# A change to a kernel

A Trainium2 kernel in raw Bass. Each change is traced through the code before it is run; then its result is given, and at the end why.

## The inputs

From the reference program:

~~~python
D_MODEL = 1024
BATCH = 1
SEQ = 128
DEPTH = 1
DEC_BATCH = 1
DEC_SEQ = 512
PAST_LEN = 128
GRID_W = 64
N_HEADS = 8
N_KV_HEADS = 2
GROUP = N_HEADS // N_KV_HEADS
HEAD_DIM = 64
ATTN_WIDTH = N_HEADS * HEAD_DIM
KV_WIDTH = N_KV_HEADS * HEAD_DIM
WINDOW = 128
BLOCK = 128
ROPE_THETA = 10000.0
AXIS_DIM = HEAD_DIM // 2
AXIS_FREQS = AXIS_DIM // 2
CONV_CH = D_MODEL - ATTN_WIDTH
CONV_K = 31
CONV_PAD = CONV_K // 2
IN_WIDTH = ATTN_WIDTH + 2 * KV_WIDTH + 2 * CONV_CH
MIX_WIDTH = ATTN_WIDTH + CONV_CH
N_KEYS = 128
N_EXPERTS = N_KEYS * N_KEYS
PEER_HEADS = 8
PEER_QDIM = 256
PEER_HALF = PEER_QDIM // 2
PEER_TOPK = 16
PEER_TOKEN_BLOCK = 128
EPS = 1e-6
kernel_name = "hybrid_dit_swa_conformer_peer_step"
_drawn_inputs = setup_inputs
def setup_inputs(seed: int = 0) -> dict:
    key = jax.random.key(seed)
    ks = jax.random.split(key, 24)
    f = jnp.float32
    n = lambda k, shape, s: jax.random.normal(k, shape, f) * s
    return {
        "x_prompt": n(ks[0], (BATCH, SEQ, D_MODEL), 1.0),
        "x_sample": n(ks[1], (DEC_BATCH, DEC_SEQ, D_MODEL), 1.0),
        "cache_k": n(ks[2], (DEC_BATCH, DEPTH, PAST_LEN, N_KV_HEADS, HEAD_DIM), 1.0),
        "cache_v": n(ks[3], (DEC_BATCH, DEPTH, PAST_LEN, N_KV_HEADS, HEAD_DIM), 1.0),
        "c": n(ks[4], (DEC_BATCH, D_MODEL), 1.0),
        "c_ctx": n(ks[5], (D_MODEL,), 1.0),
        "norm1": 1.0 + n(ks[6], (DEPTH, D_MODEL), 0.01),
        "norm2": 1.0 + n(ks[7], (DEPTH, D_MODEL), 0.01),
        "w_ada": n(ks[8], (DEPTH, D_MODEL, 6 * D_MODEL), 0.5 * D_MODEL ** -0.5),
        "b_ada": n(ks[9], (DEPTH, 6 * D_MODEL), 0.02),
        "w_in": n(ks[10], (DEPTH, D_MODEL, IN_WIDTH), D_MODEL ** -0.5),
        "w_out": n(ks[11], (DEPTH, MIX_WIDTH, D_MODEL), MIX_WIDTH ** -0.5),
        "q_norm": 1.0 + n(ks[12], (DEPTH, HEAD_DIM), 0.01),
        "k_norm": 1.0 + n(ks[13], (DEPTH, HEAD_DIM), 0.01),
        "attn_sink": n(ks[14], (DEPTH, N_HEADS), 0.5),
        "conv_dw": n(ks[15], (DEPTH, CONV_K, CONV_CH), CONV_K ** -0.5),
        "conv_dw_b": n(ks[16], (DEPTH, CONV_CH), 0.02),
        "conv_ln_g": 1.0 + n(ks[17], (DEPTH, CONV_CH), 0.01),
        "conv_ln_b": n(ks[18], (DEPTH, CONV_CH), 0.02),
        "conv_pw": n(ks[19], (DEPTH, CONV_CH, CONV_CH), CONV_CH ** -0.5),
        "peer_wq": n(ks[20], (DEPTH, D_MODEL, PEER_HEADS * PEER_QDIM), D_MODEL ** -0.5),
        "peer_keys": n(ks[21], (DEPTH, PEER_HEADS, 2, N_KEYS, PEER_HALF), PEER_HALF ** -0.5),
        "peer_u": n(ks[22], (DEPTH, N_EXPERTS, D_MODEL), D_MODEL ** -0.5),
        "peer_v": n(ks[23], (DEPTH, N_EXPERTS, D_MODEL), 1.0),
    }
def setup_inputs(seed=0):
    import zlib
    import numpy as np
    out = dict(_drawn_inputs(seed))
    spreads = {}
    factors = {'cache_k': 3.197,
     'cache_v': 11.356,
     'norm1': 5.718,
     'norm2': 11.131,
     'q_norm': 8.0,
     'k_norm': 5.518,
     'attn_sink': 8.0,
     'conv_dw_b': 4.348,
     'conv_ln_g': 36.58,
     'conv_ln_b': 17.754}
    for name, (base, spread) in spreads.items():
        noise = np.random.default_rng([zlib.crc32(name.encode()), seed]).standard_normal(out[name].shape)
        drawn = base * np.exp(spread * noise) if base else spread * noise
        out[name] = __import__('jax').numpy.asarray(drawn.astype(out[name].dtype))
    for name, factor in factors.items():
        out[name] = (out[name] * factor).astype(out[name].dtype)
    return out
~~~

## The kernel

This version passes the check below. Parts that the changes do not touch are left out, as marked.

~~~python
from contextlib import ExitStack
import concourse.bass as bass
from concourse import mybir
F32 = mybir.dt.float32
F32R = mybir.dt.float32r
BF16 = mybir.dt.bfloat16
U32 = mybir.dt.uint32
ACT = mybir.ActivationFunctionType
ALU = mybir.AluOpType
AX_X = mybir.AxisListType.X
P = 128
D = 1024
DC = D // P
T_L, T_P = 512, 128
N = T_L + T_P
TILES = N // P
TP = TILES - 1
ORDER = (4, 3, 2, 1, 0)
N_GATHER = 2
N_DENSE = TILES - N_GATHER
ND = N_DENSE * P
HEADS, KV, HD = 8, 2, 64
QC = HEADS * HD // P
QK = QC + 1
CC = 4
TAPS, PAD = 31, 15
NY = T_L + PAD + T_P
YP = T_L + PAD
PH = 8
SB = 2 * PH
TOP = 16
SLOTS = PH * TOP
KEYS = 128
EPS = 1e-6
SCALE = HD ** -0.5
MASKED = -1e30
RUNS = [(0, 1, 16), (1, 1, 8), (2, 1, 5), (3, 1, 4), (4, 1, 3), (5, 3, 2), (8, 8, 1)]
CAND = sum(n * w for _, n, w in RUNS)
RING = 4
N_ADA1, N_IN, N_G1, N_PW, N_OUT, N_ADA2, N_WQ, N_G2 = 16, 14, 8, 4, 8, 16, 16, 8
S_ADA1, S_IN, S_G1, S_PW, S_OUT, S_ADA2, S_WQ, S_G2, S_END = 0, 16, 30, 38, 42, 50, 66, 82, 90
V_NORM1, V_NORM2, V_BADA, V_COND, V_QG, V_KG, V_CW, V_CB, V_LG, V_LB, V_SINK = 0, 8, 16, 64, 80, 81, 82, 206, 210, 214, 218
V_END = V_SINK + HEADS
C_ID, C_ROT, C_MASK, C_IOTA, C_SUM, C_SPREAD, C_COS, C_SIN, C_END = 0, 128, 256, 896, 1024, 1074, 1714, 2226, 2738
M_SH1, M_SC1, M_G1, M_SH2, M_SC2, M_G2 = (8 * i for i in range(6))
GSTEPS = SLOTS // 16
SEARCH_STEPS = 5 * SB + 2 * len(RUNS) + 8 * PH + 8
GR = 4
GB = 16
JB = 8
STEPS = KEYS // JB
TG = 32
NG = ND // TG
QUAD = 4
# ... lines 55 to 67 left out
UNITS = attention_units()
def build(nc, x_in, wblk, vecs, consts, kctx, vctx, keys, table, ublk, y_out, o_k, o_v):
    ctx = ExitStack()
    with ctx:
        def sb(name, shape, dt=F32):
            return ctx.enter_context(nc.sbuf_tensor(name, shape, dt))
        def sem(name):
            return ctx.enter_context(nc.semaphore(name))
        x = sb("x", [P, DC, N])
        vec = sb("vec", [P, V_END])
        con = sb("con", [P, C_END])
        ones = sb("ones", [P, P])
        mod = sb("mod", [P, 48, 2])
        gain = sb("gain", [P, 2, 2, DC])
        scond = sb("scond", [P, DC, 2])
# ... lines 83 to 101 left out
        def view(c0, *shape):
            n = 1
            for k in shape:
                n *= k
            flat = slab[:, c0:c0 + n]
            names = "abcd"[:len(shape)]
            if len(shape) == 1:
                return flat
            return flat.rearrange(f"p ({' '.join(names)}) -> p {' '.join(names)}", **dict(zip(names, shape)))
        h = view(0, DC, N)
        ring = view(5120, RING, DC, P)
        keyT = view(9216, SB, P)
        z = view(11264, QK, N)
        GLW = PAD + T_L + PAD + T_P + PAD
        gl = view(14464, CC, GLW)
# ... lines 117 to 121 left out
        rb = view(33776, NY)
        rq = view(34432, N)
        kc = view(35072, P)
        vc = view(35200, P)
        zsq = view(14464, QK, N)
        ga, gg = view(19824, CC, 512), view(23920, CC, 512)
        gap, ggp = view(21872, CC, P), view(25968, CC, P)
        rope = view(17204, 2, 2, 512)
        q = view(11264, SB, N)
        scr = view(28016, SB, P)
        hit = view(28016, 2, TOP, CAND)
# ... lines 133 to 148 left out
        g_dram = nc.dram_tensor("g_dram", [NG, P, KEYS * TG], F32).ap()
        psum = ctx.enter_context(nc.psum_tensor("psum", [P, 8, 512], F32))
        def bank(b, n=1):
            return psum[:, b:b + n, :].rearrange("p a n -> p (a n)")
        ld_vec = sem("ld_vec"); ld_x = sem("ld_x"); ld_con = sem("ld_con"); ones_set = sem("ones_set"); cond_set = sem("cond_set")
        mod_set = sem("mod_set"); blk_done = sem("blk_done"); squares = sem("squares"); sums = sem("sums"); sums_read = sem("sums_read")
        inverse = sem("inverse"); root = sem("root"); scaled = sem("scaled"); h_ready = sem("h_ready"); lin_act = sem("lin_act")
        lin_dve = sem("lin_dve"); spread = sem("spread"); znorm = sem("znorm"); rot_done = sem("rot_done"); rot_read = sem("rot_read")
        qk_ready = sem("qk_ready"); sc_done = sem("sc_done"); sc_read = sem("sc_read"); mx_ready = sem("mx_ready"); ex_done = sem("ex_done")
        p_ready = sem("p_ready"); tp_done = sem("tp_done"); tp_read = sem("tp_read"); pv_done = sem("pv_done"); attn_ready = sem("attn_ready")
        conv_step = sem("conv_step"); centred = sem("centred"); yscaled = sem("yscaled"); y_ready = sem("y_ready"); sk_done = sem("sk_done")
# ... lines 160 to 167 left out
        ring_in = [sem(f"ring_in{i}") for i in range(RING)]
# ... lines 169 to 171 left out
        def V(col, n=1):
            return vec[:, col:col + n]
        ident = con[:, C_ID:C_ID + P]
        lin, stat = (bank(0, 2), bank(2, 2)), bank(4, 2)
# ... lines 176 to 183 left out
        def _(sp):
            def load(blk, n):
                def one(j, i=None):
                    at = blk + j
                    src = wblk[at] if i is None else wblk[bass.ds(i * RING + at, 1)].rearrange("a p c n -> (a p) c n")
                    sp.wait_ge(blk_done, at - RING + 1 if i is None else i * RING + (at - RING + 1))
                    sp.dma_start(ring[:, at % RING], src).then_inc(ring_in[at % RING], 16)
                whole = n // RING
                with sp.Fori(0, whole) as i:
                    for j in range(RING):
                        one(j, i)
                for j in range(whole * RING, n):
                    one(j)
            sp.dma_start(vec[:], vecs).then_inc(ld_vec, 16)
            for j in range(RING):
                sp.dma_start(ring[:, j], wblk[j]).then_inc(ring_in[j], 16)
            sp.dma_start(x[:], x_in).then_inc(ld_x, 16)
            for dst, src in ((con[:], consts), (kc, kctx), (vc, vctx), (keyT, keys)):
                sp.dma_start(dst, src).then_inc(ld_con, 16)
            load(RING, S_END - RING)
            for b in range(NG):
                sp.wait_ge(g_laid, 8 * (b + 1))
                sp.dma_start(g_dram[g_group(b)], gbuf[:, b % 2].rearrange("p k t -> p (k t)")).then_inc(g_out[b % 2], 16)
            for b in range(2):
                sp.wait_ge(g_out[b], 16 * (NG // 2))
# ... lines 209 to 235 left out
        def _(pe):
            def weights(seq, i=None):
                n = 16 * (seq // RING + 1)
                pe.wait_ge(ring_in[seq % RING], n if i is None else i * 16 + n)
                return ring[:, seq % RING]
            def ada(seq, n):
                with pe.Fori(0, n // RING) as i:
                    for j in range(RING):
                        w = weights(seq + j, i)
                        for c in range(DC):
                            last = pe.matmul(psum[:, 7, bass.ds(i * (2 * RING) + 2 * j, 2)], w[:, c, :], scond[:, c, :],
                                             start=(c == 0), stop=(c == DC - 1))
                        last.then_inc(blk_done, 1)
            def both(dst, w, src, l0, p0, start, stop):
                pe.matmul(dst[:, 0:512], w, src[:, l0:l0 + T_L], start=start, stop=stop)
                return pe.matmul(dst[:, 512:N], w, src[:, p0:p0 + T_P], start=start, stop=stop)
            def column_sum(src, chunks, k):
                if k:
                    pe.wait_ge(sums_read, k)
                for c in range(chunks):
                    last = both(stat, ones[:], src[:, c, :], 0, T_L, c == 0, c == chunks - 1)
                last.then_inc(sums, 1)
            def linear(dst, w, src, chunks=DC, p0=T_L):
                for c in range(chunks):
                    last = both(dst, w[:, c, :], src[:, c, :], 0, p0, c == 0, c == chunks - 1)
                last.then_inc(blk_done, 1)
            pe.wait_ge(ones_set, 1)
            pe.wait_ge(cond_set, 1)
            ada(S_ADA1, N_ADA1)
            pe.wait_ge(squares, 1)
            column_sum(h, DC, 0)
            pe.wait_ge(ld_con, 64)
            pe.wait_ge(h_ready, DC)
            for b in range(N_IN):
                if b >= 2:
                    pe.wait_ge(lin_act, b - 1)
                w = weights(S_IN + b)
                if b == 1:
                    for t in range(TILES):
                        for c in range(DC):
                            last = pe.matmul(lin[1][:, t * P:(t + 1) * P], h[:, c, t * P:(t + 1) * P], w[:, c, :],
                                             start=(c == 0), stop=(c == DC - 1))
                    last.then_inc(blk_done, 1)
                else:
                    linear(lin[b % 2], w, h)
                if b == 8:
                    pe.wait_ge(sums_read, 1)
                    for c in range(QK):
                        last = both(stat[0:2 * QK], con[:, C_SUM + 10 * c:C_SUM + 10 * c + 10], zsq[:, c, :], 0, T_L, c == 0, c == QK - 1)
                    last.then_inc(sums, 1)
            pe.wait_ge(mod_set, 1)
            ada(S_G1, N_G1)
            pe.wait_ge(root, 2)
            for c in range(QK):
                pe.wait_ge(sums_read, 2) if c < 1 else pe.wait_ge(znorm, c)
                both(stat, con[0:2 * QK, C_SPREAD + P * c:C_SPREAD + P * (c + 1)], rq[0:2 * QK, :], 0, T_L, True, True).then_inc(spread, 1)
            pe.wait_ge(mod_set, 2)
            for c in range(QK):
                pe.wait_ge(znorm, c + 1)
                if c >= 2:
                    pe.wait_ge(rot_read, c - 1)
                pe.matmul(psum[:, 6 + c % 2, :], con[:, C_ROT:C_ROT + P], z[:, c, 0:T_L], start=True, stop=True).then_inc(rot_done, 1)
            def score(un):
                t, g, spans, _, _ = UNITS[un]
                part = slice(HD * g, HD * g + HD)
                for c in range(QC):
                    k = 4 * un + c
                    if k >= 2:
                        pe.wait_ge(sc_read, k - 1)
                    for at, own, t0, m in spans:
                        kt = z[part, 0, t0 * P:(t0 + m) * P] if own else kc[part, :]
                        last = pe.matmul(psum[:, 6 + c % 2, at * P:(at + m) * P], z[part, 1 + c, t * P:(t + 1) * P], kt, start=True, stop=True)
                    last.then_inc(sc_done, 1)
            def values(un):
                t, g, spans, _, nk = UNITS[un]
                for c in range(QC):
                    k = 4 * un + c
                    pe.wait_ge(p_ready, k + 1)
                    if k >= 2:
                        pe.wait_ge(tp_read, k - 1)
                    for b in range(nk):
                        last = pe.transpose(psum[:, 2 * (k % 2), b * P:(b + 1) * P], sm[:, un % 2, c, b * P:(b + 1) * P], ident)
                    last.then_inc(tp_done, 1)
                pe.wait_ge(tp_read, 4 * un + 4)
                if un >= 2:
                    pe.wait_ge(attn_ready, un - 1)
                kb = 0
                for at, own, t0, m in spans:
                    for j in range(m):
                        v = vtok[:, t0 + j, HD * g:HD * g + HD] if own else vc[:, HD * g:HD * g + HD]
                        last = pe.matmul(psum[HD * g:HD * g + HD, 1 + 2 * (un % 2), :], v, pt[:, un % 2, at + j].rearrange("p h n -> p (h n)"),
                                         start=(kb == 0), stop=(kb == nk - 1))
                        kb += 1
                last.then_inc(pv_done, 1)
            pe.wait_ge(lin_act, N_IN)
            pe.wait_ge(rot_read, QK)
            score(0)
            for un in range(len(UNITS)):
                if un + 1 < len(UNITS):
                    if un + 1 == 2:
                        pe.wait_ge(qk_ready, QK)
                    score(un + 1)
                values(un)
            pe.wait_ge(conv_step, CC * TAPS)
            for k, src in ((2, y), (3, None)):
                pe.wait_ge(znorm, QK)
                if k == 3:
                    pe.wait_ge(sums_read, 3)
                    pe.wait_ge(squares, 2)
                    src = view(0, CC, NY)
                for c in range(CC):
                    pe.matmul(psum[:, 4, :], ones[:], src[:, c, 0:512], start=(c == 0), stop=(c == CC - 1))
                    last = pe.matmul(psum[:, 5, 0:NY - 512], ones[:], src[:, c, 512:NY], start=(c == 0), stop=(c == CC - 1))
                last.then_inc(sums, 1)
            pe.wait_ge(y_ready, CC)
            pe.wait_ge(attn_ready, len(UNITS))
            for b in range(N_PW):
                if b >= 2:
                    pe.wait_ge(lin_act, N_IN + b - 1)
                linear(lin[b % 2], weights(S_PW + b), y, CC, YP)
            pe.wait_ge(lin_act, N_IN + N_PW)
            with pe.Fori(0, N_OUT // RING) as i:
                for j in range(RING):
                    pe.wait_ge(lin_dve, i * RING + (max(j - 1, 0) + 1))
                    linear(lin[j % 2], weights(S_OUT + j, i), mix)
            pe.wait_ge(mod_set, 2)
            ada(S_ADA2, N_ADA2)
            pe.wait_ge(squares, 3)
            column_sum(h, DC, 4)
            pe.wait_ge(h_ready, 2 * DC)
            pe.wait_ge(lin_dve, N_OUT + 1)
            with pe.Fori(0, N_WQ // RING) as i:
                for j in range(RING):
                    pe.wait_ge(lin_act, i * RING + (N_IN + N_PW + max(j - 1, 0)))
                    linear(lin[j % 2], weights(S_WQ + j, i), h)
            pe.wait_ge(lin_act, N_IN + N_PW + N_WQ)
            pe.wait_ge(mod_set, 3)
            ada(S_G2, N_G2)
            pe.wait_ge(mod_set, 4)
            for k, t in enumerate(ORDER):
                if k:
                    pe.wait_ge(sk_read, k)
# ... lines 378 to 446 left out
        def _(act):
            def add_shift(half, col):
                for c in range(DC):
                    act.wait_ge(scaled, DC * half + c + 1)
                    act.activation(h[:, c, 0:T_L], h[:, c, 0:T_L], ACT.Identity, bias=mod[:, col + c, 0:1])
                    act.activation(h[:, c, T_L:N], h[:, c, T_L:N], ACT.Identity, bias=mod[:, col + c, 1:2]).then_inc(h_ready, 1)
            act.wait_ge(ld_vec, 16)
            act.activation(scond[:].rearrange("p c k -> p (c k)"), V(V_COND, 2 * DC), ACT.Silu).then_inc(cond_set, 1)
            act.wait_ge(ld_x, 16)
            act.activation(h, x[:], ACT.Square).then_inc(squares, 1)
            act.wait_ge(inverse, 1)
            act.activation(rb[:, 0:N], rb[:, 0:N], ACT.Sqrt).then_inc(root, 1)
            add_shift(0, M_SH1)
            for b in range(N_IN):
                act.wait_ge(blk_done, S_IN + b + 1)
                src = lin[b % 2][:, 0:N]
                if b == 1:
                    act.copy(vtok.rearrange("p t n -> p (t n)"), src).then_inc(lin_act, 1)
                elif b < 6:
                    c = max(b - 1, 0)
                    act.copy(z[:, c, :], src)
                    act.activation(zsq[:, c, :], src, ACT.Square).then_inc(lin_act, 1)
                else:
                    j = (b - 6) // 2
                    left, right, func = (ga, gap, ACT.Copy) if b % 2 == 0 else (gg, ggp, ACT.Sigmoid)
                    act.activation(left[:, j, :], src[:, 0:T_L], func)
                    act.activation(right[:, j, :], src[:, T_L:N], func).then_inc(lin_act, 1)
            act.wait_ge(inverse, 2)
            act.activation(rq[0:2 * QK, :], rq[0:2 * QK, :], ACT.Sqrt).then_inc(root, 1)
            def exps(un):
                _, _, _, _, nk = UNITS[un]
                act.wait_ge(mx_ready, un + 1)
                b = un % 2
                for c in range(QC):
                    act.activation(sm[:, b, c, 0:nk * P], sm[:, b, c, 0:nk * P], ACT.Exp, bias=nm[:, b, c:c + 1], accum_out=rs[:, b, c:c + 1])
                act.activation(es[:, b, :], sd[:, b, :], ACT.Exp).then_inc(ex_done, 1)
            exps(0)
            for un, (t, g, _, _, nk) in enumerate(UNITS):
                if un + 1 < len(UNITS):
                    exps(un + 1)
                if un >= 2:
                    act.wait_ge(pv_done, un - 1)
                for c in range(QC):
                    k = 4 * un + c
                    act.wait_ge(tp_done, k + 1)
                    act.copy(pt[:, un % 2, 0:nk, c, :], psum[:, 2 * (k % 2), 0:nk * P].rearrange("p (k n) -> p k n", k=nk)).then_inc(tp_read, 1)
                act.wait_ge(pv_done, un + 1)
                act.copy(mix[HD * g:HD * g + HD, 0:QC, t * P:(t + 1) * P],
                         psum[HD * g:HD * g + HD, 1 + 2 * (un % 2), :].rearrange("p (h n) -> p h n", h=QC)).then_inc(attn_ready, 1)
            act.dma_start(o_k, z[:, 0, T_L:N]).then_inc(kv_stored, 16)
            act.dma_start(o_v, vtok[:, TP, :]).then_inc(kv_stored, 16)
            act.wait_ge(centred, CC)
            act.activation(view(0, CC, NY), y, ACT.Square).then_inc(squares, 1)
            act.wait_ge(inverse, 3)
            act.activation(rb, rb, ACT.Sqrt).then_inc(root, 1)
            for c in range(CC):
                act.wait_ge(yscaled, c + 1)
                act.activation(y[:, c, :], y[:, c, :], ACT.Silu, bias=V(V_LB + c), scale=V(V_LG + c)).then_inc(y_ready, 1)
            for b in range(N_PW):
                act.wait_ge(blk_done, S_PW + b + 1)
                act.copy(mix[:, QC + b, :], lin[b % 2][:, 0:N]).then_inc(lin_act, 1)
            act.wait_ge(lin_dve, N_OUT + 1)
            act.activation(h, x[:], ACT.Square).then_inc(squares, 1)
            act.wait_ge(inverse, 4)
# ... lines 511 to 594 left out
        def _(v):
            steps = [0]
            def step(ins):
                steps[0] += 1
                return ins.then_inc(dve_step, 1)
            def settle():
                v.wait_ge(dve_step, steps[0])
            def read_mod(k, seq, n, col):
                v.wait_ge(blk_done, seq + n)
                bias = V(V_BADA + col, n).unsqueeze(2).broadcast_to([P, n, 2])
                v.tensor_tensor(mod[:, col:col + n, :], psum[:, 7, 0:2 * n].rearrange("p (c k) -> p c k", k=2), bias, ALU.add).then_inc(mod_set, 1)
                v.wait_ge(mod_set, k)
            def norm_gain(half, scale_col, norm_col):
                for k in range(2):
                    step(v.scalar_tensor_tensor(out=gain[:, half, k, :], in0=mod[:, scale_col:scale_col + DC, k], scalar=1.0,
                                                in1=V(norm_col, DC), op0=ALU.add, op1=ALU.mult))
                settle()
            def inverse_mean(k, r, src, width):
                v.wait_ge(sums, k)
                v.tensor_scalar(r, src, 1.0 / width, EPS, ALU.mult, ALU.add).then_inc(sums_read, 1)
                v.wait_ge(sums_read, k)
                v.reciprocal(r, r).then_inc(inverse, 1)
            def rms_scale(half, sum_k, root_k):
                inverse_mean(sum_k, rb[:, 0:N], stat[:, 0:N], D)
                v.wait_ge(root, root_k)
                for c in range(DC):
                    v.scalar_tensor_tensor(out=h[:, c, 0:T_L], in0=x[:, c, 0:T_L], scalar=gain[:, half, 0, c:c + 1], in1=rb[:, 0:T_L],
                                           op0=ALU.mult, op1=ALU.mult)
                    v.scalar_tensor_tensor(out=h[:, c, T_L:N], in0=x[:, c, T_L:N], scalar=gain[:, half, 1, c:c + 1], in1=rb[:, T_L:N],
                                           op0=ALU.mult, op1=ALU.mult).then_inc(scaled, 1)
            def taps(k0, k1, pair):
                for k in range(k0, k1):
                    for e in range(2):
                        c = 2 * pair + e
                        src = gl[:, c, k:k + NY]
                        w = V(V_CW + TAPS * c + k)
                        if k == 0:
                            ins = v.tensor_scalar(y[:, c, :], src, w, V(V_CB + c), ALU.mult, ALU.add)
                        else:
                            v.wait_ge(conv_step, 2 * TAPS * pair + 2 * k + e - 1)
                            ins = v.scalar_tensor_tensor(out=y[:, c, :], in0=src, scalar=w, in1=y[:, c, :], op0=ALU.mult, op1=ALU.add)
                        ins.then_inc(conv_step, 1)
            for counter in (lin_dve, dots, row_used):
                v.sem_inc(counter, 1)
            v.wait_ge(ld_vec, 16)
            read_mod(1, S_ADA1, N_ADA1, M_SH1)
            norm_gain(0, M_SC1, V_NORM1)
            v.wait_ge(ld_x, 16)
            rms_scale(0, 1, 1)
            inverse_mean(2, rq[0:2 * QK, :], stat[0:2 * QK, 0:N], HD)
            for c in range(QK):
                v.wait_ge(spread, c + 1)
                v.scalar_tensor_tensor(out=z[:, c, :], in0=z[:, c, :], scalar=V(V_QG if c else V_KG), in1=stat[:, 0:N],
                                       op0=ALU.mult, op1=ALU.mult).then_inc(znorm, 1)
            read_mod(2, S_G1, N_G1, M_G1)
            for c in range(QK):
                v.wait_ge(znorm, c + 1)
                if c >= 2:
                    v.wait_ge(qk_ready, c - 1)
                step(v.tensor_tensor(rope[:, c % 2, 0, :], z[:, c, 0:T_L], con[:, C_COS:C_COS + T_L], ALU.mult))
                v.wait_ge(rot_done, c + 1)
                v.tensor_tensor(rope[:, c % 2, 1, :], psum[:, 6 + c % 2, :], con[:, C_SIN:C_SIN + T_L], ALU.mult).then_inc(rot_read, 1)
                settle()
                v.wait_ge(rot_read, c + 1)
                v.tensor_tensor(z[:, c, 0:T_L], rope[:, c % 2, 0, :], rope[:, c % 2, 1, :], ALU.add).then_inc(qk_ready, 1)
            v.wait_ge(lin_act, N_IN)
            step(v.memset(gl[:, :, 0:PAD], 0.0))
            step(v.memset(gl[:, :, PAD + T_L:2 * PAD + T_L], 0.0))
            step(v.memset(gl[:, :, GLW - PAD:], 0.0))
            step(v.tensor_tensor(gl[:, :, PAD:PAD + T_L], ga, gg, ALU.mult))
            step(v.tensor_tensor(gl[:, :, 2 * PAD + T_L:GLW - PAD], gap, ggp, ALU.mult))
            settle()
            v.wait_ge(qk_ready, QK)
            def mask_and_max(un):
                t, g, _, m0, nk = UNITS[un]
                w, b = nk * P, un % 2
                if un >= 2:
                    v.wait_ge(tp_done, 4 * (un - 1))
                    v.wait_ge(ex_done, un - 1)
                for c in range(QC):
                    v.wait_ge(sc_done, 4 * un + c + 1)
                    v.scalar_tensor_tensor(out=sm[:, b, c, 0:w], in0=psum[:, 6 + c % 2, 0:w], scalar=SCALE,
                                           in1=con[:, C_MASK + m0 * P:C_MASK + m0 * P + w], op0=ALU.mult, op1=ALU.add).then_inc(sc_read, 1)
                v.wait_ge(sc_read, 4 * un + 4)
                step(v.tensor_reduce(mx[:, b, :], sm[:, b, :, 0:w], AX_X, ALU.max))
                settle()
                sink = V(V_SINK + 4 * g, 4)
                step(v.tensor_tensor(mx[:, b, :], mx[:, b, :], sink, ALU.max))
                settle()
                step(v.tensor_scalar(nm[:, b, :], mx[:, b, :], -1.0, None, ALU.mult))
                v.tensor_tensor(sd[:, b, :], sink, mx[:, b, :], ALU.subtract).then_inc(mx_ready, 1)
            def divide(un):
                b, nk = un % 2, UNITS[un][4]
                v.wait_ge(ex_done, un + 1)
                step(v.tensor_tensor(rd[:, b, :], rs[:, b, :], es[:, b, :], ALU.add))
                settle()
                step(v.reciprocal(rd[:, b, :], rd[:, b, :]))
                settle()
                for c in range(QC):
                    v.tensor_scalar(sm[:, b, c, 0:nk * P], sm[:, b, c, 0:nk * P], rd[:, b, c:c + 1], None, ALU.mult).then_inc(p_ready, 1)
            mask_and_max(0)
            n_units = len(UNITS)
            for un in range(n_units):
                if un + 1 < n_units:
                    mask_and_max(un + 1)
                pair, part = divmod(un, n_units // 2)
                taps(part * 7 if part else 0, min(TAPS, 7 * (part + 1)), pair)
                divide(un)
            v.wait_ge(sums, 3)
            v.tensor_scalar(rb, stat[:, 0:NY], 1.0 / (CC * P), None, ALU.mult).then_inc(sums_read, 1)
            v.wait_ge(sums_read, 3)
            v.wait_ge(conv_step, CC * TAPS)
            for c in range(CC):
                v.tensor_tensor(y[:, c, :], y[:, c, :], rb, ALU.subtract).then_inc(centred, 1)
            inverse_mean(4, rb, stat[:, 0:NY], CC * P)
            v.wait_ge(root, 3)
            v.wait_ge(centred, CC)
            for c in range(CC):
                v.tensor_tensor(y[:, c, :], y[:, c, :], rb, ALU.mult).then_inc(yscaled, 1)
            with v.Fori(0, N_OUT // RING) as i:
                for j in range(RING):
                    v.wait_ge(blk_done, i * RING + (S_OUT + j + 1))
                    for k, (c0, c1) in enumerate(((0, T_L), (T_L, N))):
                        xc = x[:, bass.ds(i * RING + j, 1), c0:c1].rearrange("p a n -> p (a n)")
                        g1 = mod[:, bass.ds(i * RING + (M_G1 + j), 1), k:k + 1].rearrange("p a n -> p (a n)")
                        last = v.scalar_tensor_tensor(out=xc, in0=lin[j % 2][:, c0:c1], scalar=g1, in1=xc, op0=ALU.mult, op1=ALU.add)
                    last.then_inc(lin_dve, 1)
            read_mod(3, S_ADA2, N_ADA2, M_SH2)
            norm_gain(1, M_SC2, V_NORM2)
            v.wait_ge(lin_dve, N_OUT + 1)
            rms_scale(1, 5, 4)
            read_mod(4, S_G2, N_G2, M_G2)
            def search(i, KT):
                k = [0]
                b4 = best[:].rearrange("p (h s) k -> p h s k", s=2)
# ... lines 730 to 951 left out
    con = np.zeros((P, C_END), np.float32)
# ... lines 953 to 977 left out
def kernel(x_prompt, x_sample, cache_k, cache_v, c, c_ctx, norm1, norm2, w_ada, b_ada, w_in, w_out, q_norm, k_norm, attn_sink,
# ... lines 979 to 985 left out
    def blocks(w):
        w = np.asarray(w)
        w = w.reshape(w.shape[0] // P, P, w.shape[1] // P, P).transpose(2, 1, 0, 3)
        return np.pad(w, ((0, 0), (0, 0), (0, DC - w.shape[2]), (0, 0)))
    a = {k: np.asarray(v) for k, v in dict(ada=w_ada[0], win=w_in[0], wout=w_out[0], pw=conv_pw[0], wq=peer_wq[0]).items()}
    pairs = np.concatenate([np.r_[h * HD:(h + 1) * HD, (h + 4) * HD:(h + 5) * HD] for h in range(4)])
    qw = HEADS * HD
    kvw = KV * HD
    uw = CC * P
    order = [np.arange(qw, qw + 2 * kvw), pairs]
    for j in range(CC):
        order += [np.arange(qw + 2 * kvw + j * P, qw + 2 * kvw + (j + 1) * P), np.arange(qw + 2 * kvw + uw + j * P, qw + 2 * kvw + uw + (j + 1) * P)]
    ada = blocks(a["ada"])
    wblk = np.concatenate([ada[0:16], blocks(a["win"][:, np.concatenate(order)]), ada[16:24], blocks(a["pw"]),
                           blocks(a["wout"][np.r_[pairs, qw:D]]), ada[24:40], blocks(a["wq"]), ada[40:48]])
    vecs = np.zeros((P, V_END), np.float32)
    def put(col, x):
        x = np.asarray(x)
        vecs[:, col:col + x.shape[1]] = x
# ... lines 1005 to 1008 left out
    put(V_QG, np.tile(np.asarray(q_norm[0]), 2)[:, None])
    put(V_KG, np.tile(np.asarray(k_norm[0]), 2)[:, None])
# ... lines 1011 to 1028 left out
    args = [nc.dram_tensor(n, x.shape, F32, kind="ExternalInput").ap() for n, x in ins.items()]
    args += [nc.dram_tensor(n, x, F32, kind="ExternalOutput").ap() for n, x in outs.items()]
    build(nc, *args)
    got = run_bass_kernel_spmd(nc, [ins], core_ids=[0]).results[0]
    def by_token(y):
        return np.ascontiguousarray(y.transpose(2, 1, 0).reshape(1, y.shape[2], D))
# ... lines 1035 to 1038 left out
~~~

## The check

Each version is built for the chip and then run in the instruction-level simulator with its race detector on. The run must end, and the outputs must be finite and agree with the reference within bounds. A version can fail by a data race, a semaphore race, a deadlock, NaN or inf, wrong values, a read of memory that it has not written, or a refusal by the build. The simulator fills memory that was never written with NaN and refuses most reads of bytes that still belong to an earlier tile. The race detector takes semaphore waits and drains, with what follows from them, as order. Queue order serves between TensorE's matmuls and transposes, except in the row-tile case below; on another engine it does not order a compute instruction's write after an earlier compute instruction's read, whatever the distance. It also counts as data races, when nothing orders them, two engines on one PSUM bank and 32-partition quadrant, reads included; two matmuls from different row tiles of one tiling mode into one bank and quadrant; and two Pool instructions in which different Q7 cores both read or both write the same 16 partitions, the cores being counted from each operand's start partition. A wait on an engine's compute instruction covers its earlier compute instructions. Most reads of SBUF or PSUM bytes last written under another tensor's name are refused, padding included.

## Change 1, to the kernel above

~~~diff
--- before.py
+++ after.py
@@ -37,8 +37,10 @@
 RUNS = [(0, 1, 16), (1, 1, 8), (2, 1, 5), (3, 1, 4), (4, 1, 3), (5, 3, 2), (8, 8, 1)]
 CAND = sum(n * w for _, n, w in RUNS)
 RING = 4
-N_ADA1, N_IN, N_G1, N_PW, N_OUT, N_ADA2, N_WQ, N_G2 = 16, 14, 8, 4, 8, 16, 16, 8
-S_ADA1, S_IN, S_G1, S_PW, S_OUT, S_ADA2, S_WQ, S_G2, S_END = 0, 16, 30, 38, 42, 50, 66, 82, 90
+N_ADA1, N_IN, N_ADA2, N_PW, N_OUT, N_WQ = 16, 14, 32, 4, 8, 16
+S_ADA1, S_IN, S_ADA2, S_PW, S_OUT, S_WQ, S_END = 0, 16, 30, 62, 66, 74, 90
+ADA_G = 4
+IN_K, IN_V = 2 * CC, 2 * CC + 1
 V_NORM1, V_NORM2, V_BADA, V_COND, V_QG, V_KG, V_CW, V_CB, V_LG, V_LB, V_SINK = 0, 8, 16, 64, 80, 81, 82, 206, 210, 214, 218
 V_END = V_SINK + HEADS
 C_ID, C_ROT, C_MASK, C_IOTA, C_SUM, C_SPREAD, C_COS, C_SIN, C_END = 0, 128, 256, 896, 1024, 1074, 1714, 2226, 2738
@@ -123,10 +125,11 @@
         rq = view(34432, N)
         kc = view(35072, P)
         vc = view(35200, P)
-        zsq = view(14464, QK, N)
+        zsq = view(28016, QK, N)
         ga, gg = view(19824, CC, 512), view(23920, CC, 512)
         gap, ggp = view(21872, CC, P), view(25968, CC, P)
-        rope = view(17204, 2, 2, 512)
+        rope = view(28016, 2, 2, 512)
+        modrow = (view(19824, 4, ADA_G * P), view(3072, 2, ADA_G * P))
         q = view(11264, SB, N)
         scr = view(28016, SB, P)
         hit = view(28016, 2, TOP, CAND)
@@ -151,7 +154,7 @@
         def bank(b, n=1):
             return psum[:, b:b + n, :].rearrange("p a n -> p (a n)")
         ld_vec = sem("ld_vec"); ld_x = sem("ld_x"); ld_con = sem("ld_con"); ones_set = sem("ones_set"); cond_set = sem("cond_set")
-        mod_set = sem("mod_set"); blk_done = sem("blk_done"); squares = sem("squares"); sums = sem("sums"); sums_read = sem("sums_read")
+        mod_set = sem("mod_set"); row_copied = sem("row_copied"); ada_tp = sem("ada_tp"); blk_done = sem("blk_done"); squares = sem("squares"); sums = sem("sums"); sums_read = sem("sums_read")
         inverse = sem("inverse"); root = sem("root"); scaled = sem("scaled"); h_ready = sem("h_ready"); lin_act = sem("lin_act")
         lin_dve = sem("lin_dve"); spread = sem("spread"); znorm = sem("znorm"); rot_done = sem("rot_done"); rot_read = sem("rot_read")
         qk_ready = sem("qk_ready"); sc_done = sem("sc_done"); sc_read = sem("sc_read"); mx_ready = sem("mx_ready"); ex_done = sem("ex_done")
@@ -195,9 +198,11 @@
                 for j in range(whole * RING, n):
                     one(j)
             sp.dma_start(vec[:], vecs).then_inc(ld_vec, 16)
-            for j in range(RING):
+            for j in range(2):
                 sp.dma_start(ring[:, j], wblk[j]).then_inc(ring_in[j], 16)
             sp.dma_start(x[:], x_in).then_inc(ld_x, 16)
+            for j in range(2, RING):
+                sp.dma_start(ring[:, j], wblk[j]).then_inc(ring_in[j], 16)
             for dst, src in ((con[:], consts), (kc, kctx), (vc, vctx), (keyT, keys)):
                 sp.dma_start(dst, src).then_inc(ld_con, 16)
             load(RING, S_END - RING)
@@ -238,14 +243,17 @@
                 n = 16 * (seq // RING + 1)
                 pe.wait_ge(ring_in[seq % RING], n if i is None else i * 16 + n)
                 return ring[:, seq % RING]
-            def ada(seq, n):
-                with pe.Fori(0, n // RING) as i:
-                    for j in range(RING):
-                        w = weights(seq + j, i)
-                        for c in range(DC):
-                            last = pe.matmul(psum[:, 7, bass.ds(i * (2 * RING) + 2 * j, 2)], w[:, c, :], scond[:, c, :],
-                                             start=(c == 0), stop=(c == DC - 1))
-                        last.then_inc(blk_done, 1)
+            def ada(seq, b):
+                for j in range(ADA_G):
+                    w = weights(seq + j)
+                    for c in range(DC):
+                        last = pe.matmul(psum[0:2, b, j * P:(j + 1) * P], scond[:, c, :], w[:, c, :], start=(c == 0), stop=(c == DC - 1))
+                    last.then_inc(blk_done, 1)
+            def ada_turn(rows_, b, g):
+                for j in range(ADA_G):
+                    col = 2 * (ADA_G * g + j)
+                    last = pe.transpose(psum[:, b, col:col + 2], rows_[0:2, j * P:(j + 1) * P], con[0:2, C_ID:C_ID + 2])
+                return last
             def both(dst, w, src, l0, p0, start, stop):
                 pe.matmul(dst[:, 0:512], w, src[:, l0:l0 + T_L], start=start, stop=stop)
                 return pe.matmul(dst[:, 512:N], w, src[:, p0:p0 + T_P], start=start, stop=stop)
@@ -261,35 +269,40 @@
                 last.then_inc(blk_done, 1)
             pe.wait_ge(ones_set, 1)
             pe.wait_ge(cond_set, 1)
-            ada(S_ADA1, N_ADA1)
-            pe.wait_ge(squares, 1)
-            column_sum(h, DC, 0)
+            groups1 = N_ADA1 // ADA_G
+            for g in range(groups1):
+                if g == groups1 // 2:
+                    pe.wait_ge(squares, 1)
+                    column_sum(h, DC, 0)
+                ada(S_ADA1 + ADA_G * g, g)
             pe.wait_ge(ld_con, 64)
+            pe.wait_ge(row_copied, groups1)
+            for g in range(groups1):
+                last = ada_turn(modrow[0][:, g], 7, g)
+            last.then_inc(ada_tp, 1)
             pe.wait_ge(h_ready, DC)
             for b in range(N_IN):
                 if b >= 2:
                     pe.wait_ge(lin_act, b - 1)
                 w = weights(S_IN + b)
-                if b == 1:
+                if b == IN_V:
                     for t in range(TILES):
                         for c in range(DC):
-                            last = pe.matmul(lin[1][:, t * P:(t + 1) * P], h[:, c, t * P:(t + 1) * P], w[:, c, :],
+                            last = pe.matmul(lin[b % 2][:, t * P:(t + 1) * P], h[:, c, t * P:(t + 1) * P], w[:, c, :],
                                              start=(c == 0), stop=(c == DC - 1))
                     last.then_inc(blk_done, 1)
                 else:
                     linear(lin[b % 2], w, h)
-                if b == 8:
-                    pe.wait_ge(sums_read, 1)
-                    for c in range(QK):
-                        last = both(stat[0:2 * QK], con[:, C_SUM + 10 * c:C_SUM + 10 * c + 10], zsq[:, c, :], 0, T_L, c == 0, c == QK - 1)
-                    last.then_inc(sums, 1)
-            pe.wait_ge(mod_set, 1)
-            ada(S_G1, N_G1)
+            pe.wait_ge(lin_act, N_IN)
+            pe.wait_ge(sums_read, 1)
+            for c in range(QK):
+                last = both(stat[0:2 * QK], con[:, C_SUM + 10 * c:C_SUM + 10 * c + 10], zsq[:, c, :], 0, T_L, c == 0, c == QK - 1)
+            last.then_inc(sums, 1)
             pe.wait_ge(root, 2)
             for c in range(QK):
                 pe.wait_ge(sums_read, 2) if c < 1 else pe.wait_ge(znorm, c)
                 both(stat, con[0:2 * QK, C_SPREAD + P * c:C_SPREAD + P * (c + 1)], rq[0:2 * QK, :], 0, T_L, True, True).then_inc(spread, 1)
-            pe.wait_ge(mod_set, 2)
+            pe.wait_ge(mod_set, 1)
             for c in range(QK):
                 pe.wait_ge(znorm, c + 1)
                 if c >= 2:
@@ -327,26 +340,35 @@
                                          start=(kb == 0), stop=(kb == nk - 1))
                         kb += 1
                 last.then_inc(pv_done, 1)
-            pe.wait_ge(lin_act, N_IN)
+            def conv_sum(src):
+                for c in range(CC):
+                    pe.matmul(psum[:, 4, :], ones[:], src[:, c, 0:512], start=(c == 0), stop=(c == CC - 1))
+                    last = pe.matmul(psum[:, 5, 0:NY - 512], ones[:], src[:, c, 512:NY], start=(c == 0), stop=(c == CC - 1))
+                last.then_inc(sums, 1)
+            pe.wait_ge(znorm, QK)
+            pe.wait_ge(conv_step, CC * TAPS)
+            conv_sum(y)
             pe.wait_ge(rot_read, QK)
             score(0)
+            pe.wait_ge(sums_read, 3)
+            pe.wait_ge(squares, 2)
+            conv_sum(view(0, CC, NY))
+            groups2 = N_ADA2 // ADA_G
             for un in range(len(UNITS)):
                 if un + 1 < len(UNITS):
                     if un + 1 == 2:
                         pe.wait_ge(qk_ready, QK)
                     score(un + 1)
+                if un >= 2:
+                    pe.wait_ge(row_copied, groups1 + un - 1)
+                    last = ada_turn(modrow[1][:, un % 2], 5, un - 2)
+                if un == 1:
+                    pe.wait_ge(sums_read, 4)
+                if 1 <= un <= groups2:
+                    ada(S_ADA2 + ADA_G * (un - 1), 4)
                 values(un)
-            pe.wait_ge(conv_step, CC * TAPS)
-            for k, src in ((2, y), (3, None)):
-                pe.wait_ge(znorm, QK)
-                if k == 3:
-                    pe.wait_ge(sums_read, 3)
-                    pe.wait_ge(squares, 2)
-                    src = view(0, CC, NY)
-                for c in range(CC):
-                    pe.matmul(psum[:, 4, :], ones[:], src[:, c, 0:512], start=(c == 0), stop=(c == CC - 1))
-                    last = pe.matmul(psum[:, 5, 0:NY - 512], ones[:], src[:, c, 512:NY], start=(c == 0), stop=(c == CC - 1))
-                last.then_inc(sums, 1)
+            assert len(UNITS) == groups2 + 2
+            last.then_inc(ada_tp, 1)
             pe.wait_ge(y_ready, CC)
             pe.wait_ge(attn_ready, len(UNITS))
             for b in range(N_PW):
@@ -359,7 +381,6 @@
                     pe.wait_ge(lin_dve, i * RING + (max(j - 1, 0) + 1))
                     linear(lin[j % 2], weights(S_OUT + j, i), mix)
             pe.wait_ge(mod_set, 2)
-            ada(S_ADA2, N_ADA2)
             pe.wait_ge(squares, 3)
             column_sum(h, DC, 4)
             pe.wait_ge(h_ready, 2 * DC)
@@ -369,9 +390,6 @@
                     pe.wait_ge(lin_act, i * RING + (N_IN + N_PW + max(j - 1, 0)))
                     linear(lin[j % 2], weights(S_WQ + j, i), h)
             pe.wait_ge(lin_act, N_IN + N_PW + N_WQ)
-            pe.wait_ge(mod_set, 3)
-            ada(S_G2, N_G2)
-            pe.wait_ge(mod_set, 4)
             for k, t in enumerate(ORDER):
                 if k:
                     pe.wait_ge(sk_read, k)
@@ -454,23 +472,29 @@
             act.activation(scond[:].rearrange("p c k -> p (c k)"), V(V_COND, 2 * DC), ACT.Silu).then_inc(cond_set, 1)
             act.wait_ge(ld_x, 16)
             act.activation(h, x[:], ACT.Square).then_inc(squares, 1)
-            act.wait_ge(inverse, 1)
-            act.activation(rb[:, 0:N], rb[:, 0:N], ACT.Sqrt).then_inc(root, 1)
+            def copy_rows(seq, dst, b):
+                act.wait_ge(blk_done, seq + ADA_G)
+                act.copy(dst[0:2, :], psum[0:2, b, :]).then_inc(row_copied, 1)
+            groups1 = N_ADA1 // ADA_G
+            for g in range(groups1):
+                if g == groups1 // 2:
+                    act.wait_ge(inverse, 1)
+                    act.activation(rb[:, 0:N], rb[:, 0:N], ACT.Sqrt).then_inc(root, 1)
+                copy_rows(S_ADA1 + ADA_G * g, modrow[0][:, g], g)
             add_shift(0, M_SH1)
             for b in range(N_IN):
                 act.wait_ge(blk_done, S_IN + b + 1)
                 src = lin[b % 2][:, 0:N]
-                if b == 1:
+                if b == IN_V:
                     act.copy(vtok.rearrange("p t n -> p (t n)"), src).then_inc(lin_act, 1)
-                elif b < 6:
-                    c = max(b - 1, 0)
+                elif b >= IN_K:
+                    c = max(b - IN_V, 0)
                     act.copy(z[:, c, :], src)
                     act.activation(zsq[:, c, :], src, ACT.Square).then_inc(lin_act, 1)
                 else:
-                    j = (b - 6) // 2
                     left, right, func = (ga, gap, ACT.Copy) if b % 2 == 0 else (gg, ggp, ACT.Sigmoid)
-                    act.activation(left[:, j, :], src[:, 0:T_L], func)
-                    act.activation(right[:, j, :], src[:, T_L:N], func).then_inc(lin_act, 1)
+                    act.activation(left[:, b // 2, :], src[:, 0:T_L], func)
+                    act.activation(right[:, b // 2, :], src[:, T_L:N], func).then_inc(lin_act, 1)
             act.wait_ge(inverse, 2)
             act.activation(rq[0:2 * QK, :], rq[0:2 * QK, :], ACT.Sqrt).then_inc(root, 1)
             def exps(un):
@@ -480,10 +504,19 @@
                 for c in range(QC):
                     act.activation(sm[:, b, c, 0:nk * P], sm[:, b, c, 0:nk * P], ACT.Exp, bias=nm[:, b, c:c + 1], accum_out=rs[:, b, c:c + 1])
                 act.activation(es[:, b, :], sd[:, b, :], ACT.Exp).then_inc(ex_done, 1)
+            act.wait_ge(centred, CC)
+            act.activation(view(0, CC, NY), y, ACT.Square).then_inc(squares, 1)
             exps(0)
+            act.wait_ge(inverse, 3)
+            act.activation(rb, rb, ACT.Sqrt).then_inc(root, 1)
+            for c in range(CC):
+                act.wait_ge(yscaled, c + 1)
+                act.activation(y[:, c, :], y[:, c, :], ACT.Silu, bias=V(V_LB + c), scale=V(V_LG + c)).then_inc(y_ready, 1)
             for un, (t, g, _, _, nk) in enumerate(UNITS):
                 if un + 1 < len(UNITS):
                     exps(un + 1)
+                if 1 <= un <= N_ADA2 // ADA_G:
+                    copy_rows(S_ADA2 + ADA_G * (un - 1), modrow[1][:, (un - 1) % 2], 4)
                 if un >= 2:
                     act.wait_ge(pv_done, un - 1)
                 for c in range(QC):
@@ -495,13 +528,6 @@
                          psum[HD * g:HD * g + HD, 1 + 2 * (un % 2), :].rearrange("p (h n) -> p h n", h=QC)).then_inc(attn_ready, 1)
             act.dma_start(o_k, z[:, 0, T_L:N]).then_inc(kv_stored, 16)
             act.dma_start(o_v, vtok[:, TP, :]).then_inc(kv_stored, 16)
-            act.wait_ge(centred, CC)
-            act.activation(view(0, CC, NY), y, ACT.Square).then_inc(squares, 1)
-            act.wait_ge(inverse, 3)
-            act.activation(rb, rb, ACT.Sqrt).then_inc(root, 1)
-            for c in range(CC):
-                act.wait_ge(yscaled, c + 1)
-                act.activation(y[:, c, :], y[:, c, :], ACT.Silu, bias=V(V_LB + c), scale=V(V_LG + c)).then_inc(y_ready, 1)
             for b in range(N_PW):
                 act.wait_ge(blk_done, S_PW + b + 1)
                 act.copy(mix[:, QC + b, :], lin[b % 2][:, 0:N]).then_inc(lin_act, 1)
@@ -599,10 +625,10 @@
                 return ins.then_inc(dve_step, 1)
             def settle():
                 v.wait_ge(dve_step, steps[0])
-            def read_mod(k, seq, n, col):
-                v.wait_ge(blk_done, seq + n)
+            def read_mod(k, b, n, col):
+                v.wait_ge(ada_tp, k)
                 bias = V(V_BADA + col, n).unsqueeze(2).broadcast_to([P, n, 2])
-                v.tensor_tensor(mod[:, col:col + n, :], psum[:, 7, 0:2 * n].rearrange("p (c k) -> p c k", k=2), bias, ALU.add).then_inc(mod_set, 1)
+                v.tensor_tensor(mod[:, col:col + n, :], psum[:, b, 0:2 * n].rearrange("p (c k) -> p c k", k=2), bias, ALU.add).then_inc(mod_set, 1)
                 v.wait_ge(mod_set, k)
             def norm_gain(half, scale_col, norm_col):
                 for k in range(2):
@@ -614,8 +640,7 @@
                 v.tensor_scalar(r, src, 1.0 / width, EPS, ALU.mult, ALU.add).then_inc(sums_read, 1)
                 v.wait_ge(sums_read, k)
                 v.reciprocal(r, r).then_inc(inverse, 1)
-            def rms_scale(half, sum_k, root_k):
-                inverse_mean(sum_k, rb[:, 0:N], stat[:, 0:N], D)
+            def rms_scale(half, root_k):
                 v.wait_ge(root, root_k)
                 for c in range(DC):
                     v.scalar_tensor_tensor(out=h[:, c, 0:T_L], in0=x[:, c, 0:T_L], scalar=gain[:, half, 0, c:c + 1], in1=rb[:, 0:T_L],
@@ -637,16 +662,26 @@
             for counter in (lin_dve, dots, row_used):
                 v.sem_inc(counter, 1)
             v.wait_ge(ld_vec, 16)
-            read_mod(1, S_ADA1, N_ADA1, M_SH1)
+            v.wait_ge(ld_x, 16)
+            inverse_mean(1, rb[:, 0:N], stat[:, 0:N], D)
+            read_mod(1, 7, N_ADA1, M_SH1)
             norm_gain(0, M_SC1, V_NORM1)
-            v.wait_ge(ld_x, 16)
-            rms_scale(0, 1, 1)
+            rms_scale(0, 1)
+            step(v.memset(gl[:, :, 0:PAD], 0.0))
+            step(v.memset(gl[:, :, PAD + T_L:2 * PAD + T_L], 0.0))
+            step(v.memset(gl[:, :, GLW - PAD:], 0.0))
+            for pair in range(CC // 2):
+                two = slice(2 * pair, 2 * pair + 2)
+                v.wait_ge(lin_act, 4 * (pair + 1))
+                step(v.tensor_tensor(gl[:, two, PAD:PAD + T_L], ga[:, two], gg[:, two], ALU.mult))
+                step(v.tensor_tensor(gl[:, two, 2 * PAD + T_L:GLW - PAD], gap[:, two], ggp[:, two], ALU.mult))
+                settle()
+                taps(0, TAPS, pair)
             inverse_mean(2, rq[0:2 * QK, :], stat[0:2 * QK, 0:N], HD)
             for c in range(QK):
                 v.wait_ge(spread, c + 1)
                 v.scalar_tensor_tensor(out=z[:, c, :], in0=z[:, c, :], scalar=V(V_QG if c else V_KG), in1=stat[:, 0:N],
                                        op0=ALU.mult, op1=ALU.mult).then_inc(znorm, 1)
-            read_mod(2, S_G1, N_G1, M_G1)
             for c in range(QK):
                 v.wait_ge(znorm, c + 1)
                 if c >= 2:
@@ -657,14 +692,6 @@
                 settle()
                 v.wait_ge(rot_read, c + 1)
                 v.tensor_tensor(z[:, c, 0:T_L], rope[:, c % 2, 0, :], rope[:, c % 2, 1, :], ALU.add).then_inc(qk_ready, 1)
-            v.wait_ge(lin_act, N_IN)
-            step(v.memset(gl[:, :, 0:PAD], 0.0))
-            step(v.memset(gl[:, :, PAD + T_L:2 * PAD + T_L], 0.0))
-            step(v.memset(gl[:, :, GLW - PAD:], 0.0))
-            step(v.tensor_tensor(gl[:, :, PAD:PAD + T_L], ga, gg, ALU.mult))
-            step(v.tensor_tensor(gl[:, :, 2 * PAD + T_L:GLW - PAD], gap, ggp, ALU.mult))
-            settle()
-            v.wait_ge(qk_ready, QK)
             def mask_and_max(un):
                 t, g, _, m0, nk = UNITS[un]
                 w, b = nk * P, un % 2
@@ -692,25 +719,25 @@
                 settle()
                 for c in range(QC):
                     v.tensor_scalar(sm[:, b, c, 0:nk * P], sm[:, b, c, 0:nk * P], rd[:, b, c:c + 1], None, ALU.mult).then_inc(p_ready, 1)
-            mask_and_max(0)
-            n_units = len(UNITS)
-            for un in range(n_units):
-                if un + 1 < n_units:
-                    mask_and_max(un + 1)
-                pair, part = divmod(un, n_units // 2)
-                taps(part * 7 if part else 0, min(TAPS, 7 * (part + 1)), pair)
-                divide(un)
             v.wait_ge(sums, 3)
             v.tensor_scalar(rb, stat[:, 0:NY], 1.0 / (CC * P), None, ALU.mult).then_inc(sums_read, 1)
             v.wait_ge(sums_read, 3)
             v.wait_ge(conv_step, CC * TAPS)
             for c in range(CC):
                 v.tensor_tensor(y[:, c, :], y[:, c, :], rb, ALU.subtract).then_inc(centred, 1)
+            v.wait_ge(qk_ready, QK)
+            mask_and_max(0)
             inverse_mean(4, rb, stat[:, 0:NY], CC * P)
             v.wait_ge(root, 3)
             v.wait_ge(centred, CC)
             for c in range(CC):
                 v.tensor_tensor(y[:, c, :], y[:, c, :], rb, ALU.mult).then_inc(yscaled, 1)
+            for un in range(len(UNITS)):
+                if un + 1 < len(UNITS):
+                    mask_and_max(un + 1)
+                divide(un)
+            read_mod(2, 5, N_ADA2, M_G1)
+            norm_gain(1, M_SC2, V_NORM2)
             with v.Fori(0, N_OUT // RING) as i:
                 for j in range(RING):
                     v.wait_ge(blk_done, i * RING + (S_OUT + j + 1))
@@ -719,11 +746,9 @@
                         g1 = mod[:, bass.ds(i * RING + (M_G1 + j), 1), k:k + 1].rearrange("p a n -> p (a n)")
                         last = v.scalar_tensor_tensor(out=xc, in0=lin[j % 2][:, c0:c1], scalar=g1, in1=xc, op0=ALU.mult, op1=ALU.add)
                     last.then_inc(lin_dve, 1)
-            read_mod(3, S_ADA2, N_ADA2, M_SH2)
-            norm_gain(1, M_SC2, V_NORM2)
             v.wait_ge(lin_dve, N_OUT + 1)
-            rms_scale(1, 5, 4)
-            read_mod(4, S_G2, N_G2, M_G2)
+            inverse_mean(5, rb[:, 0:N], stat[:, 0:N], D)
+            rms_scale(1, 4)
             def search(i, KT):
                 k = [0]
                 b4 = best[:].rearrange("p (h s) k -> p h s k", s=2)
@@ -992,12 +1017,13 @@
     qw = HEADS * HD
     kvw = KV * HD
     uw = CC * P
-    order = [np.arange(qw, qw + 2 * kvw), pairs]
+    order = []
     for j in range(CC):
         order += [np.arange(qw + 2 * kvw + j * P, qw + 2 * kvw + (j + 1) * P), np.arange(qw + 2 * kvw + uw + j * P, qw + 2 * kvw + uw + (j + 1) * P)]
+    order += [np.arange(qw, qw + 2 * kvw), pairs]
     ada = blocks(a["ada"])
-    wblk = np.concatenate([ada[0:16], blocks(a["win"][:, np.concatenate(order)]), ada[16:24], blocks(a["pw"]),
-                           blocks(a["wout"][np.r_[pairs, qw:D]]), ada[24:40], blocks(a["wq"]), ada[40:48]])
+    wblk = np.concatenate([ada[:N_ADA1], blocks(a["win"][:, np.concatenate(order)]), ada[N_ADA1:], blocks(a["pw"]),
+                           blocks(a["wout"][np.r_[pairs, qw:D]]), blocks(a["wq"])])
     vecs = np.zeros((P, V_END), np.float32)
     def put(col, x):
         x = np.asarray(x)
~~~

### Trace

1. The hunks, in order.
- Constants: `N_ADA2` = 32, `S_ADA2, S_PW, S_OUT, S_WQ` = 30, 62, 66, 74, `IN_K, IN_V` = 8, 9.
- Views: `zsq` and `rope` move to 28016; `modrow` is new at 19824 and 3072.
- New semaphores `row_copied`, `ada_tp`.
- SP: `x` loads after ring slots 0 and 1.
- PE: `ada` writes `psum[0:2, b]`; `ada_turn` transposes into bank 7 or 5; the `zsq` sum follows the input loop; both `conv_sum` calls precede attention; ada groups run inside the unit loop; the `mod_set` 3 and 4 waits go.
- ACT: `copy_rows`, new block mapping, conv norm ahead of the unit loop.
- DVE: `read_mod` waits on `ada_tp`; `taps` and conv norm move early.
- Host: conv columns first, `wblk` reordered.

2. Do blocks match their consumers? `wblk` holds 16+14+32+4+8+16 = 90 = `S_END`. Input blocks 0 to 7 alternate value and gate, index `b // 2`. Block 8 is k, `c = max(-1, 0)` = 0; block 9 is v in `lin[1]`; blocks 10 to 13 give c = 1 to 4. `ada[16:]` lands in `mod` columns 16 to 47: G1, SH2, SC2, G2. Slot `seq % RING` and count `16 * (seq // RING + 1)` agree with the loader: block 30 is slot 2, count 128.

3. Are the new operands legal? `ada` has lhsT `scond[:, c, :]` [128, 2], rhs [128, 128], output [2, 128] inside one bank. The four groups of a bank run one after another, and the Trainium skill, "PSUM — Partial Sum Buffer", states that a group's first matmul clears bits and leaves data. `ada_turn` takes [2, 128] with a [2, 2] identity, both from partition 0, and writes [128, 2] fp32; `ld_con` 64 is waited just before it. Every turn uses the same row tile and its own columns, up to 2·31+2 = 64.

4. First phase, any cycle or bank clash? PE runs groups 0 and 1 (banks 0, 1), `column_sum` (banks 4, 5), groups 2 and 3. ACT copies bank g after `blk_done` 4, 8, 12, 16 while PE is on another bank. `inverse` 1 needs only `sums` 1, which PE issues before group 2. `row_copied` 4 precedes the turns and all `lin` writes to banks 0 to 3. `ada_tp` 1 releases the read of bank 7, and `mod_set` 1 precedes the rotation matmuls into it. `modrow[0]` covers 19824 to 21872, exactly `ga`; ACT writes `ga` after `blk_done` 17, issued after the turns, so the overwrite is ordered.

5. Early convolution. `lin_act` 4 covers blocks 0 to 3 (chunks 0, 1) and 8 covers chunks 2, 3. `settle()` orders memsets and products before `taps`. After tap k, e of a pair the count is 62·pair+2k+e+1; the wait 62·pair+2k+e−1 is the previous tap of that chunk: pair 0, k=1, e=0 waits 1; pair 1, k=30, e=1 waits 122; the total is 124 = `CC * TAPS`. `gl` spans 14464 to 17204 and `zsq` has left it.

6. Overlaps. The views of `y`, `sm`, `pt`, `mix`, `vtok` are left out. Among printed views: `rope` (28016 to 30064) lies in `zsq` (to 31216), and DVE writes it after `sums` 2, the matmuls that read `zsq`. `v.wait_ge(qk_ready, QK)` stands before `mask_and_max(0)`, so attention writes follow the last `rope` read. `view(0, CC, NY)` ends at 4·655 = 2620, below `modrow[1]` (3072 to 4096); both lie in `h`, whose last reader is covered by ACT's wait for `blk_done` 30. All are views of `slab`, so no name changes.

7. Counter order. `sums`: 1 column sum, 2 `zsq`, 3 and 4 conv, 5 second norm; `sums_read` follows the same order. `inverse` 1 to 4, `root` 1 to 4 and `squares` 1 to 3 keep their sequence. `conv_sum(y)` writes banks 4, 5 after `znorm` 5, the last `stat` read. The second waits `sums_read` 3 and `squares` 2. `rb` is rewritten after `sums` 4, which follows `squares` 2, which follows `centred` 4. The in-place multiply of `y` follows ACT's Square read through the same chain.

8. Does the reordered start block? PE: `conv_sum`, then `score(0)`, whose k=2 needs `sc_read` 1. DVE needs only `sums` 3 to centre and reach `mask_and_max(0)`. ACT squares, runs `exps(0)` on `mx_ready` 1, waits `inverse` 3. PE issues `sums` 4, DVE gives `inverse` 3, ACT `root` 3, DVE `yscaled`, then `mask_and_max(1)` feeds `score(1)`. Each wait is met by something issued earlier.

9. Unit loop. `attention_units` is left out; five tiles by two groups gives 10 = `groups2 + 2`, as the assert demands.
- un=1: `sums_read` 4 frees banks 4, 5; group 0 into bank 4; ACT copies at `blk_done` 34 into slot 0, `row_copied` 5.
- un=2: PE waits 5, turns slot 0, then group 1 overwrites bank 4.
- un=5: waits 8, turns group 3 from slot 1, which ACT filled at un=4.
- un=9: waits 12, turns group 7; no further `ada`.
Is a slot refilled under its reader? Group g's copy waits on `blk_done` issued at un=g+1, after the turn of g−2 at un=g, and a wait covers PE's earlier instructions. Attention uses banks 0 to 3, 6, 7. `score` and `values` bind their own `last`, so `ada_tp` 2 sits on the final turn.

10. With `taps` gone from between mask and divide, does a DVE hazard open? `mx`, `nm`, `sd` slots are rewritten after `ex_done` un−1. `rd` of un−2 is covered by `tp_done` 4(un−1), which follows `p_ready`. `rs` is rewritten after `mx_ready`, issued after `divide(un−2)`. None leaned on `conv_step`.

11. Removed waits. `read_mod(2, 5, ...)` waits its own `mod_set` 2 before G1 and SC2 are read, and PE waits `mod_set` 2 before `column_sum` rewrites bank 5. The later Square into `h` waits `lin_dve` 9, past all turns. `blk_done` still reaches 90 at the last query block. The lines after the dropped `mod_set` 4 wait are left out; the printed `lin_act` and `h_ready` waits cover banks 0 to 5.

12. No traced place led to a failure. The riskiest new access is the reuse of bank 4 and the two `modrow[1]` slots inside the unit loop, closed by `pe.wait_ge(row_copied, groups1 + un - 1)`, `pe.wait_ge(sums_read, 4)` and ACT's `act.wait_ge(blk_done, seq + ADA_G)`. What remains open is the unprinted placement of the attention buffers. The version is expected to pass.

Verdict before the run: it passes the check (chance of passing: 77 in 100).

### Result

The version passed the check.

## Why change 1 passed

A near version read memory that it had not written, or went out of bounds:

~~~text
RuntimeError: Attempt to read data for psum tensor psum (id: 1) accessed memory that's partially uninitialized
~~~

From that version to this one:

~~~diff
--- before.py
+++ after.py
@@ -155,5 +155,5 @@
             return psum[:, b:b + n, :].rearrange("p a n -> p (a n)")
         ld_vec = sem("ld_vec"); ld_x = sem("ld_x"); ld_con = sem("ld_con"); ones_set = sem("ones_set"); cond_set = sem("cond_set")
-        mod_set = sem("mod_set"); ada_rows = sem("ada_rows"); row_copied = sem("row_copied"); ada_tp = sem("ada_tp"); blk_done = sem("blk_done"); squares = sem("squares"); sums = sem("sums"); sums_read = sem("sums_read")
+        mod_set = sem("mod_set"); row_copied = sem("row_copied"); ada_tp = sem("ada_tp"); blk_done = sem("blk_done"); squares = sem("squares"); sums = sem("sums"); sums_read = sem("sums_read")
         inverse = sem("inverse"); root = sem("root"); scaled = sem("scaled"); h_ready = sem("h_ready"); lin_act = sem("lin_act")
         lin_dve = sem("lin_dve"); spread = sem("spread"); znorm = sem("znorm"); rot_done = sem("rot_done"); rot_read = sem("rot_read")
@@ -250,5 +250,4 @@
                         last = pe.matmul(psum[0:2, b, j * P:(j + 1) * P], scond[:, c, :], w[:, c, :], start=(c == 0), stop=(c == DC - 1))
                     last.then_inc(blk_done, 1)
-                pe.sem_inc(ada_rows, 1)
             def ada_turn(rows_, b, g):
                 for j in range(ADA_G):
@@ -474,6 +473,6 @@
             act.wait_ge(ld_x, 16)
             act.activation(h, x[:], ACT.Square).then_inc(squares, 1)
-            def copy_rows(n, dst, b):
-                act.wait_ge(ada_rows, n)
+            def copy_rows(seq, dst, b):
+                act.wait_ge(blk_done, seq + ADA_G)
                 act.copy(dst[0:2, :], psum[0:2, b, :]).then_inc(row_copied, 1)
             groups1 = N_ADA1 // ADA_G
@@ -482,5 +481,5 @@
                     act.wait_ge(inverse, 1)
                     act.activation(rb[:, 0:N], rb[:, 0:N], ACT.Sqrt).then_inc(root, 1)
-                copy_rows(g + 1, modrow[0][:, g], g)
+                copy_rows(S_ADA1 + ADA_G * g, modrow[0][:, g], g)
             add_shift(0, M_SH1)
             for b in range(N_IN):
@@ -518,5 +517,5 @@
                     exps(un + 1)
                 if 1 <= un <= N_ADA2 // ADA_G:
-                    copy_rows(groups1 + un, modrow[1][:, (un - 1) % 2], 4)
+                    copy_rows(S_ADA2 + ADA_G * (un - 1), modrow[1][:, (un - 1) % 2], 4)
                 if un >= 2:
                     act.wait_ge(pv_done, un - 1)
~~~

The weak point is ACT's copy of an `ada` group out of PSUM: `act.copy(dst[0:2, :], psum[0:2, b, :])` reads 512 columns that four accumulation groups write, 128 each. It is held by `act.wait_ge(blk_done, seq + ADA_G)`, met by `last.then_inc(blk_done, 1)` on the final matmul of the fourth block. The values are 4, 8, 12, 16 in the first phase and 34 to 62 in the unit loop.

The near version released the copy with `pe.sem_inc(ada_rows, 1)` after the loop, an increment attached to no matmul. The rule comes from the Trainium skill, "PSUM — Partial Sum Buffer": a sequencer instruction waits only for earlier instructions to be dispatched, so its increment can fire while a matmul is in flight, whereas an increment attached to the matmul fires on completion, and matmuls complete in program order.

The message reports a read of `psum` that is "partially uninitialized". It names no instruction; likely it is the first copy, of bank 0, made before the last block's columns were written. On a chip the same early copy would likely meet TensorE's write in one bank and quadrant (not run). The simulator pass settles nothing about the chip.

The trace in hindsight. Step 4 decided it, with step 9 for the unit loop: the copies follow `blk_done` 4, 8, 12, 16, then 34 onward. Neither step remarked that the increment rides on the matmul itself, which is what the near version lacked. One statement is false: step 1 says both `conv_sum` calls precede attention, but the second follows `score(0)`; both precede only the unit loop, and the verdict does not rest on it. Step 6 left the views of `y`, `sm`, `pt`, `mix`, `vtok` unjudged; step 9 inferred 10 units from the assert because `attention_units` is not printed; step 11 stopped at left-out lines after the dropped `mod_set` 4 wait. The pass settles all three for the simulator.

To carry over. When a change adds a semaphore that lets another engine read a matmul result from PSUM, check that the increment is attached to the last matmul or a later one by `then_inc`, or comes behind a wait or an explicit drain of TensorE that covers that matmul, and is not a bare standalone increment issued after it, and that the waited count includes every block the read spans.
